# A change to a kernel

A Trainium2 kernel in raw Bass. Each change is traced through the code before it is run; then its result is given, and at the end why.

## The inputs

From the reference program:

~~~python
D_MODEL = 2048
BATCH = 1
SEQ = 256
DEPTH = 1
HEAD_DIM = 64
SWA_Q_HEADS = D_MODEL // (2 * HEAD_DIM)
SWA_KV_HEADS = max(1, SWA_Q_HEADS // 8)
SWA_GROUP = SWA_Q_HEADS // SWA_KV_HEADS
SWA_WINDOW = 128
SWA_BLOCK = 128
MOBA_HEADS = D_MODEL // (2 * HEAD_DIM)
MOBA_BLOCK = 256
MOBA_TOPK = 3
MOBA_Q_CHUNK = 32
N_HEADS = SWA_Q_HEADS + MOBA_HEADS
D_SWA = SWA_Q_HEADS * HEAD_DIM
D_SWA_KV = SWA_KV_HEADS * HEAD_DIM
D_MOBA = MOBA_HEADS * HEAD_DIM
D_MIX = D_SWA + D_MOBA
D_QKV = D_SWA + 2 * D_SWA_KV + 3 * D_MOBA
SPLIT_POINTS = [D_SWA, D_SWA + D_SWA_KV, D_SWA + 2 * D_SWA_KV,
                D_SWA + 2 * D_SWA_KV + D_MOBA, D_SWA + 2 * D_SWA_KV + 2 * D_MOBA]
REL_BUCKETS = 32
REL_MAX_DISTANCE = 2048
N_GROUPS = 4
EXPERTS_PER_GROUP = 8
N_EXPERTS = N_GROUPS * EXPERTS_PER_GROUP
D_EXPERT = 512
EXPERT_TOPK = 2
EPS = 1e-6
NEG = -1e30
SCALE = 1.0 / math.sqrt(HEAD_DIM)
kernel_name = 'hybrid_swa_sink_moba_hmoe_adaln'
_drawn_inputs = setup_inputs
def setup_inputs(seed: int = 0) -> dict:
    key = jax.random.key(seed)
    ks = jax.random.split(key, 20)
    def nrm(k, shape, scale):
        return jax.random.normal(k, shape, jnp.float32) * scale
    d = D_MODEL
    return {
        'x': nrm(ks[0], (BATCH, SEQ, d), 1.0),
        'c': nrm(ks[1], (BATCH, d), 1.0),
        'rel_bias': nrm(ks[2], (REL_BUCKETS, N_HEADS), 0.5),
        'w_ada': nrm(ks[3], (DEPTH, d, 6 * d), 0.5 * d ** -0.5),
        'b_ada': nrm(ks[4], (DEPTH, 6 * d), 0.1),
        'norm1_g': 1.0 + nrm(ks[5], (DEPTH, d), 0.02),
        'norm2_g': 1.0 + nrm(ks[6], (DEPTH, d), 0.02),
        'w_qkv': nrm(ks[7], (DEPTH, d, D_QKV), d ** -0.5),
        'attn_sinks': nrm(ks[8], (DEPTH, SWA_Q_HEADS), 0.5),
        'swa_out_g': 1.0 + nrm(ks[9], (DEPTH, D_SWA), 0.02),
        'moba_out_g': 1.0 + nrm(ks[10], (DEPTH, D_MOBA), 0.02),
        'w_o': nrm(ks[11], (DEPTH, D_MIX, d), D_MIX ** -0.5),
        'w_group': nrm(ks[12], (DEPTH, d, N_GROUPS), d ** -0.5),
        'b_group': nrm(ks[13], (DEPTH, N_GROUPS), 0.01),
        'w_expert_router': nrm(ks[14], (DEPTH, d, N_EXPERTS), d ** -0.5),
        'b_expert_router': nrm(ks[15], (DEPTH, N_EXPERTS), 0.01),
        'w_gate': nrm(ks[16], (DEPTH, N_EXPERTS, d, D_EXPERT), d ** -0.5),
        'w_up': nrm(ks[17], (DEPTH, N_EXPERTS, d, D_EXPERT), d ** -0.5),
        'w_down': nrm(ks[18], (DEPTH, N_EXPERTS, D_EXPERT, d), D_EXPERT ** -0.5),
        'final_g': 1.0 + nrm(ks[19], (d,), 0.02),
    }
def setup_inputs(seed=0):
    import zlib
    import numpy as np
    out = dict(_drawn_inputs(seed))
    spreads = {}
    factors = {'norm1_g': 6.597,
     'norm2_g': 4.979,
     'attn_sinks': 8.0,
     'swa_out_g': 8.0,
     'moba_out_g': 8.0,
     'b_group': 8.0,
     'b_expert_router': 27.238,
     'final_g': 8.372}
    for name, (base, spread) in spreads.items():
        noise = np.random.default_rng([zlib.crc32(name.encode()), seed]).standard_normal(out[name].shape)
        drawn = base * np.exp(spread * noise) if base else spread * noise
        out[name] = __import__('jax').numpy.asarray(drawn.astype(out[name].dtype))
    for name, factor in factors.items():
        out[name] = (out[name] * factor).astype(out[name].dtype)
    return out
~~~

## The kernel

This version passes the check below. Parts that the changes do not touch are left out, as marked.

~~~python
import math
from contextlib import ExitStack
import numpy as np
import concourse.bass as bass
from concourse import mybir
F32 = mybir.dt.float32
I32 = mybir.dt.int32
ALU = mybir.AluOpType
ACT = mybir.ActivationFunctionType
AX = mybir.AxisListType
P = 128
D = 2048
T = 256
H = T // P
KT = D // P
HD = 64
NHA, NHB = 16, 16
NH = NHA + NHB
KVA = 2
# ... lines 20 to 23 left out
E = G * EPG
FE = 512
NR = G + E
SLOTS = 64
# ... lines 28 to 33 left out
CW = 256
QT = 4
QC = QT * P
# ... lines 37 to 39 left out
HALF = D // 2
SH1, SC1, G1, SH2, SC2, G2 = range(6)
# ... lines 42 to 56 left out
C_ID, C_TRI, C_ONE = 0, P, 2 * P
C_IOTA = 3 * P
C_DG = C_IOTA + SLOTS
# ... lines 60 to 62 left out
PAIRS = 2 * T
ROUNDS = T // SLOTS
def constants():
    c = np.zeros((P, C_N + PAIRS), np.float32)
    c[:, C_ID:C_ID + P] = np.eye(P)
    c[:, C_TRI:C_TRI + P] = np.triu(np.ones((P, P)), 1)
    c[:, C_ONE:C_ONE + P] = 1.0
    c[:, C_IOTA:C_IOTA + SLOTS] = np.arange(SLOTS)
    c[:, C_N:C_N + PAIRS] = np.arange(PAIRS)
# ... lines 72 to 82 left out
HALVES = [(G1, 0), (G1, 1), (SC2, 0), (SC2, 1), (SH2, 0), (SH2, 1), (G2, 1), (G2, 0)]
# ... lines 84 to 95 left out
ROW_NO = {row: n + 1 for n, row in enumerate(ROWS)}
SUMS = [0, 1, 2, half_part(0), 3, half_part(1), half_part(2), half_part(3), half_part(4), half_part(5)]
SUM_NO = {u: n + 1 for n, u in enumerate(SUMS)}
def stream_plan():
# ... lines 100 to 134 left out
    add("bias", 0, "bias", NHA)
    add("bias", 1, "bias", NH)
# ... lines 137 to 151 left out
def layer_kernel(nc, x, c, rel_bias, w_ada, b_ada, norm1_g, norm2_g, w_qkv, attn_sinks, swa_out_g,
# ... lines 153 to 166 left out
    with ExitStack() as ctx:
        def sb(name, n, dt=F32):
            return ctx.enter_context(nc.sbuf_tensor(name, [P, n], dt))
        def sem(name):
            return ctx.enter_context(nc.semaphore(name))
        ring = sb("ring", RING * SLOT)
        r12 = sb("r12", 2 * H * D + SLOTS)
        r1, r2 = r12[:, 0:H * D], r12[:, H * D:2 * H * D]
        r3 = sb("r3", H * D)
        W = sb("W", 7424)
# ... lines 177 to 183 left out
        base_i = sb("base_i", ROUNDS * E, I32)
        PS = ctx.enter_context(nc.psum_tensor("PS", [P, 8, 512], F32))
# ... lines 186 to 193 left out
        x1 = r3[:, :].rearrange("p (h n) -> p h n", h=H)
        acc = x1
        hTc = r12[:, 0:KT * PAIRS].rearrange("p (k n) -> p k n", n=PAIRS)
        VW = (KVA + NHB) * HD
        v_sb = W[:, 0:H * VW].rearrange("p (h n) -> p h n", h=H)
        o = H * VW
        kTa = W[:, o:o + 2 * KVA * T].rearrange("p (b t) -> p b t", t=T)
        o += 2 * KVA * T
        L = W[:, o:o + 4 * 384].rearrange("p (b t) -> p b t", b=4)
        PT = W[:, o + 4 * 384:o + 8 * 384].rearrange("p (b t) -> p b t", b=4)
        Ls = [L[:, i] for i in range(4)]
        NL = len(Ls)
        acc_of = [W[:, 6400:6400 + HALF], W[:, 5376:5376 + HALF]]
        rowsA, rowsB = W[:, 6400:6400 + T], W[:, 6400 + T:6400 + 2 * T]
        line = W[0:NH, o:o + 2 * UL]
        relb = W[0:BUCKETS, o + 2 * UL:o + 2 * UL + NH]
        u_sb = W[0:NH, o + 2 * UL + NH:o + 3 * UL + NH]
        vrow = W[:, 4736:4864]
        wr, wrA = (W[:, n:n + KT * NR].rearrange("p (t n) -> p t n", n=NR) for n in (3328, 3904))
        wrB = W[:, 4480:4480 + KT * NR]
        lgT = W[0:NR, 5056:5056 + T]
        abT = W[0:2 * KT, 2688:2688 + P]
        rb, rbs, bw = (W[:, 2816 + NR * i:2816 + NR * (i + 1)] for i in range(3))
        sqt = W[:, 0:4 * T].rearrange("p (b t) -> p b t", t=T)
        sqsum = gysq[:, 2 * T:3 * T]
        RT0 = 2304
        yd = W[:, 0:D]
        EQ = W[:, 2048:2560].rearrange("p (h n) -> p h n", h=H)
        selg = W[:, 3584:4096].rearrange("p (h n) -> p h n", h=H)
        selT = W[:, 4096:4352]
        ex, hid = [W[:, 4352 + T * i:4352 + T * (i + 1)] for i in range(2)]
        hidT = W[:, 5120:5376].rearrange("p (b n) -> p b n", b=2)
        g2b = W[:, 5376:5376 + D]
# ... lines 227 to 233 stand in the diff
        rev = cst[:, C_REV:C_REV + P]
        tri = cst[:, C_TRI:C_TRI + P]
        ones = cst[:, C_ONE:C_ONE + P]
        iota = cst[:, C_IOTA:C_IOTA + SLOTS]
        at = [0]
        def small(n):
            at[0] += n
            assert at[0] <= 665
            return sm[:, at[0] - n:at[0]]
        ssum, rstd = small(H), small(H)
        cT, cE = small(KT), small(KT)
        cols = small(8 * KT)
        g1T, goT, bshT, bscT, g1c, B2n, A2n, g2n = (cols[:, KT * i:KT * (i + 1)] for i in range(8))
        A1, B1, B2, A2 = small(KT), small(KT), small(KT), small(KT)
        BA2 = sm[:, at[0] - 2 * KT:at[0]]
        dmy = small(1)
        sink, nsink = small(NHA), small(NHA)
        nmx, psum_, rden = (small(NH * 2).rearrange("p (h t) -> p h t", t=2) for _ in range(3))
        esink = small(NHA * 2).rearrange("p (h t) -> p h t", t=2)
        part = small(H * 4).rearrange("p (h c) -> p h c", h=H)
        posx, gatex = (small(H * (E + 4)).rearrange("p (h e) -> p h e", h=H) for _ in range(2))
        posm, gates = posx[:, :, 0:E], gatex[:, :, 0:E]
        rt_at = [RT0]
        def rt(*dims):
            n = int(np.prod(dims))
            v = W[:, rt_at[0]:rt_at[0] + n]
# ... lines 260 to 266 left out
        R_in, R_in2, R_o1, R_o2, R_t8 = (rt(H, EPG) for _ in range(5))
        R_gm, R_v1, R_v2, R_m, R_e2, R_w1 = (rt(H) for _ in range(6))
# ... lines 269 to 271 left out
        fgb, sqr = slot(FG)[:, 0:D], r12[:, 0:512]
        x_in, cst_in, small_in, line_in = sem("x_in"), sem("cst_in"), sem("small_in"), sem("line_in")
        c_in, vrow_in, vec_ps, qb_ps = (sem(n) for n in ("c_in", "vrow_in", "vec_ps", "qb_ps"))
        landed = [sem(f"landed{s}") for s in range(RING)]
        pe_chunk = sem("pe_chunk")
        ab_ok, rows_ok, sum_ps, sum_ok = sem("ab_ok"), sem("rows_ok"), sem("sum_ps"), sem("sum_ok")
        tx_ps, xT_ok, wo_ps, x1T_ok, sqx_ok, sqs_ok = (sem(n) for n in ("tx_ps", "xT_ok", "wo_ps", "x1T_ok", "sqx_ok", "sqs_ok"))
        ss_ps, wrA_ok, bw_ok, bw_ps, ab2_ok, ab2_ps, abT_ok, ab_out, ab2_in = (
            sem(n) for n in ("ss_ps", "wrA_ok", "bw_ok", "bw_ps", "ab2_ok", "ab2_ps", "abT_ok", "ab_out", "ab2_in"))
        tk_ps, x1_ok, brow_in, fin_ps, fin_ok, ynA_ok, ynB_ok = (
            sem(n) for n in ("tk_ps", "x1_ok", "brow_in", "fin_ps", "fin_ok", "ynA_ok", "ynB_ok"))
        u_ps, u_ok, u_out = sem("u_ps"), sem("u_ok"), sem("u_out")
        ss_ok, ms_ok, rt_ok, id_ok = sem("ss_ok"), sem("ms_ok"), sem("rt_ok"), sem("id_ok")
        tr_ps, tr_act, tr_dve = sem("tr_ps"), sem("tr_act"), sem("tr_dve")
        aff_act, aff_dve = sem("aff_act"), sem("aff_dve")
        silu_e, silu_c = sem("silu_e"), sem("silu_c")
        qkv_ok = sem("qkv_ok")
        s_ps, lg_ok, p_ok, ysq_ok = sem("s_ps"), sem("lg_ok"), sem("p_ok"), sem("ysq_ok")
        pn_ok, pt_ps, pt_ok, y_ps, y_ok, sq_ok, yss_ps = (sem("pn_ok"), sem("pt_ps"), sem("pt_ok"), sem("y_ps"),
                                                          sem("y_ok"), sem("sq_ok"), sem("yss_ps"))
        yms_ok, yrt_ok = sem("yms_ok"), sem("yrt_ok")
        rw_in = sem("rw_in")
        rl_ps, rl_ok, rt_ps, pos_ps, mem_ok, ge_in, ge_ok, e2_in, e2_ok = (
            sem("rl_ps"), sem("rl_ok"), sem("rt_ps"), sem("pos_ps"), sem("mem_ok"), sem("ge_in"),
# ... lines 296 to 302 stand in the diff
            sem("cnt_ps"), sem("cnt_ok"), sem("base_ps"), sem("base_ok"), sem("gat_ok"), sem("win_ok"),
            sem("pairs_in"), sem("pad_ok"), sem("shift_ok"))
        fg_in = sem("fg_in")
        f_ms, f_rt, f_r, o_ok, o_out = (sem("f_ms"), sem("f_rt"),
                                                    sem("f_r"), sem("o_ok"), sem("o_out"))
        v_ch, a_ch = sem("v_ch"), sem("a_ch")
        def on_ring(eng, kind, i):
            s, _, value = number[kind, i]
            eng.wait_ge(landed[s], value)
            return slot(s)
        def chain(eng, s):
            n = [0]
            def link(ins):
                n[0] += 1
                ins.then_inc(s, 1)
                eng.wait_ge(s, n[0])
            return link
# ... lines 320 to 336 left out
        def _(sp):
            sp.dma_start(cT, c[0].rearrange("(p t) -> p t", t=KT)).then_inc(c_in, 16)
            sp.dma_start(cst[:, :], cst_d[:, 0:C_N]).then_inc(cst_in, 16)
            def first_inputs():
# ... lines 341 to 345 left out
                sp.dma_start(vrow[2 * KT:7 * KT, :],
                             b_ada[0, 0:5 * D].rearrange("(t p) -> t p", p=P)).then_inc(vrow_in, 16)
                sp.dma_start(vrow[7 * KT:8 * KT, :], norm2_g[0].rearrange("(t p) -> t p", p=P)).then_inc(vrow_in, 16)
            def read_by(sp, who, value):
                sp.wait_ge({"pe": pe_chunk, "qkv": qb_ps, "rows": rows_ok, "bias": lg_ok, "x": tx_ps, "wo": wo_ps}[who], value)
# ... lines 351 to 354 left out
            def expert_chunk(e, k, s):
# ... lines 356 to 359 left out
                return (slot(s).rearrange("p (t n) -> p t n", n=D), down_v[e, :, 2 * (k - 4):2 * (k - 4) + 2, :])
# ... lines 361 to 368 left out
            for kind, i, s, _, _ in order:
# ... lines 370 to 375 left out
                if kind == "rows" and i[0] < QT:
                    q, k = i
                    rows4 = here.rearrange("p (t a n) -> p t a n", t=4, a=2)
                    for a in (SH1, SC1):
                        n0 = a * D + q * QC
                        load(s, turn if a == SH1 else 1, rows4[:, :, a], ada_v[:, 4 * k:4 * k + 4, n0:n0 + QC])
                elif kind == "rows":
                    u, k = i
                    pt_, half = HALVES[u - QT]
                    n0 = pt_ * D + half * HALF
                    load(s, turn, here.rearrange("p (t n) -> p t n", t=4), ada_v[:, 4 * k:4 * k + 4, n0:n0 + HALF])
# ... lines 387 to 393 left out
                elif kind == "bias":
# ... lines 395 to 400 left out
                else:
                    g, half = i
                    if g:
                        n0 = 512 * g + CW * half
                        load(s, turn, here.rearrange("p (t n) -> p t n", t=KT), wo_v[:, :, n0:n0 + CW])
# ... lines 406 to 410 left out
            def final_gain():
                sp.dma_start(fgb, bass.AP(final_g.tensor, final_g.offset, [[0, P], [1, D]])).then_inc(fg_in, 16)
# ... lines 413 to 416 left out
            with sp.If(n_over > 0):
                sp.wait_ge(fg_in, 16)
                with sp.Fori(1, ROUNDS) as r:
                    with sp.Fori(0, E // 4) as g:
# ... lines 421 to 425 left out
                sp.wait_ge(pe_chunk, PE0 + ROUNDS * EXP_CHUNKS * E)
                final_gain()
            for k in range(2 * H):
                h, n0 = k // 2, k % 2 * (D // 2)
                sp.wait_ge(o_ok, k + 1)
                sp.dma_start(out_v[:, h, n0:n0 + D // 2], acc[:, h, n0:n0 + D // 2]).then_inc(o_out, 16)
            sp.wait_ge(o_out, 16 * 2 * H)
        @block.gpsimd
        def _(pool):
# ... lines 435 to 437 left out
            nc.gpsimd.memset(r12[:, KT * PAIRS:KT * PAIRS + SLOTS], 0.0).then_inc(pad_ok, 1)
# ... lines 439 to 447 left out
                    nc.gpsimd.tensor_tensor(total, total, sq[:, b % 2 * T:(b % 2 + 1) * T], ALU.add).then_inc(ysq_ok, 1)
                    pool.wait_ge(ysq_ok, b - i)
            for b in range(KT):
                add_square(b)
            pool.wait_ge(y_ok, NH // 2)
            pool.wait_ge(pt_ok, NH)
            pool.wait_ge(y_ps, NH // 2)
            pool.dma_start(wr[:, :, 0:G], w_group[0].rearrange("(t p) n -> p t n", p=P)).then_inc(rw_in, 16)
            pool.dma_start(wr[:, :, G:NR], w_router[0].rearrange("(t p) n -> p t n", p=P)).then_inc(rw_in, 16)
            pool.dma_start(rb[:, 0:G], bass.AP(b_group.tensor, b_group.offset, [[0, P], [1, G]])).then_inc(rw_in, 16)
            pool.dma_start(rb[:, G:NR], bass.AP(b_router.tensor, b_router.offset, [[0, P], [1, E]])).then_inc(rw_in, 16)
            pool.wait_ge(yss_ps, 2)
            pool.dma_start(iota_pairs, cst_d[:, C_N:C_N + PAIRS]).then_inc(pairs_in, 16)
            pool.wait_ge(abT_ok, 1)
            pool.dma_start(m_scr, abT).then_inc(ab_out, 16)
            pool.wait_ge(ab_out, 16)
# ... lines 464 to 482 stand in the diff
                with pool.Fori(1, ROUNDS) as r:
                    with pool.Fori(0, E // 4) as g:
                        windows(r, g)
        @block.scalar
        def _(act):
            A = nc.scalar
            act.wait_ge(c_in, 16)
            A.activation(cE, cT, ACT.Exp, scale=-1.0).then_inc(silu_e, 1)
            act.wait_ge(x_in, 16)
            for h in range(H):
                if h:
                    act.wait_ge(ss_ok, h)
                A.activation(junk, x0[:, h, :], ACT.Square, accum_out=ssum[:, h:h + 1]).then_inc(ss_ok, 1)
            act.wait_ge(ms_ok, 1)
            A.activation(rstd, rstd, ACT.Sqrt).then_inc(rt_ok, 1)
            for i in range(0, KT // 2, 2):
                act.wait_ge(tr_ps, i + 1)
                A.activation(hT[:, 2 * i:2 * i + 2, :], PS[:, i % 4, :].rearrange("p (k t) -> p k t", k=2),
                             ACT.Copy).then_inc(tr_act, 1)
            def affine(q):
# ... lines 503 to 506 left out
                for t in (QT * q, QT * q + 2):
                    A.activation(hT[:, t, :], hT[:, t, :], ACT.Identity, scale=A1[:, t:t + 1],
                                 bias=B1[:, t:t + 1]).then_inc(aff_act, 1)
            affine(0)
            for k in range(4):
                if k == 3:
                    affine(1)
                for b in range(4):
# ... lines 515 to 517 left out
                    if k < 2:
                        A.activation(query(k, b), backwards(ps), ACT.Copy, scale=-SCALE).then_inc(qkv_ok, 1)
                    elif k == 2:
                        act.wait_ge(pad_ok, 3)
                        A.activation(own_half(b, 0), half_rows(ps, 0), ACT.Copy)
                        A.activation(own_half(b, 1), half_rows(ps, 1), ACT.Copy).then_inc(qkv_ok, 1)
                    else:
                        A.activation(value(b), ps, ACT.Copy).then_inc(qkv_ok, 1)
            affine(2)
            affine(3)
            A.activation(dmy, ones[:, 0:1], ACT.Exp)
            act.wait_ge(qb_ps, QT * QB + 1)
            ps = PS[:, 0, :]
            for g in range(KVA):
                for r in range(2):
                    A.activation(kTa[64 * r:64 * r + 64, 2 * g + r, :], ps[64 * g:64 * g + 64, 0:T], ACT.Copy)
            A.activation(v_sb[:, :, 0:P], ps[:, T:2 * T].rearrange("p (h n) -> p h n", h=H), ACT.Copy).then_inc(qkv_ok, 1)
            def exps(h):
                act.wait_ge(lg_ok, h + 1)
                Lh = Ls[h % NL]
                A.activation(Lh[:, 0:T], Lh[:, 0:T], ACT.Exp, bias=nmx[:, h, 0:1], scale=-1.0,
                             accum_out=psum_[:, h, 0:1])
                last = A.activation(Lh[:, T:384], Lh[:, T:384], ACT.Exp, bias=nmx[:, h, 1:2], scale=-1.0,
                                    accum_out=psum_[:, h, 1:2])
                if h < NHA:
                    last = A.activation(esink[:, h, :], nmx[:, h, :], ACT.Exp, bias=sink[:, h:h + 1])
                last.then_inc(p_ok, 1)
            def pt_evac(h):
# ... lines 546 to 548 left out
                A.activation(PT[:, h % 4, :], PS[:, 2 + h % 2, 0:384], ACT.Copy).then_inc(pt_ok, 1)
            def squares(b):
                act.wait_ge(y_ok, b + 1)
                i, n = divmod(b, KT // 2)
                if n == 0:
                    A.activation(ysq[:, i * T:(i + 1) * T], yT[:, b, :], ACT.Square).then_inc(sq_ok, 1)
                else:
                    if b >= 3:
                        act.wait_ge(ysq_ok, b - 2 - (b - 2) // (KT // 2))
                    A.activation(sq[:, b % 2 * T:(b % 2 + 1) * T], yT[:, b, :], ACT.Square).then_inc(sq_ok, 1)
            def x_evac(j):
                act.wait_ge(tx_ps, j + 1)
                A.activation(x1T[:, 2 * j:2 * j + 2, :], PS[:, 7, :].rearrange("p (b t) -> p b t", b=2),
                             ACT.Copy).then_inc(xT_ok, 1)
            act.wait_ge(small_in, 16)
            for h in range(NH + 7):
# ... lines 565 to 572 left out
                if h == NH:
                    A.activation(dmy, dmy, ACT.Sqrt)
                if h == NH + 1:
                    act.wait_ge(yms_ok, 1)
                    A.activation(rowsA, rowsA, ACT.Sqrt).then_inc(yrt_ok, 1)
# ... lines 578 to 580 left out
            A.activation(rowsB, rowsB, ACT.Sqrt).then_inc(yrt_ok, 1)
            for n in range(KT):
                act.wait_ge(x1T_ok, n + 1)
                if n == 0:
                    A.activation(sqsum, x1T[:, n, :], ACT.Square).then_inc(sqx_ok, 1)
                else:
                    if n >= 5:
                        act.wait_ge(sqs_ok, n - 4)
                    A.activation(sqt[:, n % 4, :], x1T[:, n, :], ACT.Square).then_inc(sqx_ok, 1)
            act.wait_ge(ab2_ps, 1)
            A.activation(abT, PS[0:2 * KT, 5, 0:P], ACT.Copy).then_inc(abT_ok, 1)
            act.wait_ge(ms_ok, 2)
            A.activation(rstd, rstd, ACT.Sqrt).then_inc(rt_ok, 1)
            A.activation(dmy, dmy, ACT.Exp)
            act.wait_ge(rl_ps, 1)
            A.activation(lgT, PS[0:NR, 4, 0:T], ACT.Copy).then_inc(rl_ok, 1)
            def tokens_evac(i):
                h, n0 = i // 4, i % 4 * 512
                act.wait_ge(tk_ps, i + 1)
                A.activation(x1[:, h, n0:n0 + 512], PS[:, i % 4, :], ACT.Copy).then_inc(x1_ok, 1)
            for i in range(3):
                tokens_evac(i)
            act.wait_ge(ge_in, 1)
            A.activation(R_ge, R_ge, ACT.Exp).then_inc(ge_ok, 1)
            tokens_evac(3)
            tokens_evac(4)
            act.wait_ge(e2_in, 1)
            A.activation(R_e2, R_e2, ACT.Exp).then_inc(e2_ok, 1)
            tokens_evac(5)
            act.wait_ge(cnt_ps, 1)
            A.activation(cntT, PS[0:E, 6, 0:P], ACT.Copy).then_inc(cnt_ok, 1)
# ... lines 612 to 620 stand in the diff
                A.activation(g2b[:, 512 * b:512 * b + 512], PS[:, 4 + b, :], ACT.Copy).then_inc(fin_ok, 1)
            def selT_evac(p):
                act.wait_ge(st_ps, p + 1)
                A.activation(selT, PS[:, 2, 0:T], ACT.Copy).then_inc(selT_ok, 1)
            def expert_group(q):
                def exp_gate(i):
                    act.wait_ge(pe_chunk, PE0 + 24 * q + GU_END[i])
                    if i:
                        act.wait_ge(hid_ok, 4 * q + i)
                    A.activation(ex, PS[:, i % 2, 0:T], ACT.Exp, scale=-1.0).then_inc(ex_ok, 1)
                def hidT_evac(i):
                    act.wait_ge(hd_ps, 4 * q + i + 1)
                    A.activation(hidT, PS[:, 3, 0:T].rearrange("p (b n) -> p b n", b=2), ACT.Copy).then_inc(hidT_ok, 1)
                exp_gate(0)
                selT_evac(2 * q)
                exp_gate(1)
                hidT_evac(0)
# ... lines 638 to 643 left out
            with act.Fori(0, E // 4) as g:
# ... lines 645 to 647 left out
            with act.If(n_over > 0):
                with act.Fori(1, ROUNDS) as r:
                    with act.Fori(0, E // 4) as g:
                        expert_group(E // 4 * r + g)
                act.wait_ge(acc_ok, 4 * E * ROUNDS + 1)
            for h in range(H):
                for ch in range(4):
                    act.wait_ge(acc_ok, 8 * (E // 2 - 1) + 4 * h + ch + 2)
                    A.activation(sqr, acc[:, h, 512 * ch:512 * ch + 512], ACT.Square,
# ... lines 657 to 659 left out
                A.activation(rstd[:, h:h + 1], rstd[:, h:h + 1], ACT.Sqrt).then_inc(f_r, 1)
        @block.vector
        def _(dve):
            V = nc.vector
            link = chain(dve, v_ch)
            def mean_sq(dst, src, n):
                link(V.tensor_scalar(dst, src, 1.0 / n, EPS, ALU.mult, ALU.add))
# ... lines 667 to 669 left out
            V.tensor_tensor(cT, cT, cE, ALU.mult).then_inc(silu_c, 1)
# ... lines 671 to 673 left out
            def row():
                u, t = ROWS[row_at[0]]
                w = on_ring(dve, "rows", (u, t // 4)).rearrange("p (t n) -> p t n", t=4)[:, t % 4]
                total = acc_of[u in IN_LOW]
                if t == 0:
                    if u in BUFFER_BEFORE:
                        dve.wait_ge(sum_ps, SUM_NO[BUFFER_BEFORE[u]])
                    ins = V.tensor_scalar(total, w, cT[:, 0:1], None, ALU.mult)
                else:
                    dve.wait_ge(rows_ok, ROW_NO[u, t - 1])
                    ins = V.scalar_tensor_tensor(total, w, cT[:, t:t + 1], total, ALU.mult, ALU.add)
                ins.then_inc(rows_ok, 1)
                row_at[0] += 1
            def shift_scale(q):
# ... lines 688 to 692 left out
                V.tensor_tensor(A1[:, ts], A1[:, ts], g1T[:, ts], ALU.mult).then_inc(ab_ok, 1)
# ... lines 694 to 697 left out
                for t in (QT * q + 1, QT * q + 3):
                    V.tensor_scalar(hT[:, t, :], hT[:, t, :], A1[:, t:t + 1], B1[:, t:t + 1], ALU.mult,
                                    ALU.add).then_inc(aff_dve, 1)
            def columns(j):
# ... lines 702 to 707 left out
                if pt_ == SC2:
                    link(V.tensor_tensor(dst, dst, g2n[:, 8 * half:8 * half + 8], ALU.mult))
            def add_part(q, n):
# ... lines 711 to 713 left out
                if k < 2:
                    V.scalar_tensor_tensor(query(k, b), backwards(ps), -SCALE, query(k, b), ALU.mult,
# ... lines 716 to 722 left out
            for _ in range(4):
                row()
            dve.wait_ge(ss_ok, H)
            V.tensor_scalar(rstd, ssum, 1.0 / D, EPS, ALU.mult, ALU.add).then_inc(ms_ok, 1)
            for _ in range(2):
                row()
# ... lines 729 to 731 left out
            for h in range(H):
                V.tensor_scalar(idr[:, h * P:(h + 1) * P], ident, rstd[:, h:h + 1], None, ALU.mult).then_inc(id_ok, 1)
            for _ in range(2):
                row()
            for i in range(1, KT // 2, 2):
                dve.wait_ge(tr_ps, i + 1)
                V.tensor_copy(hT[:, 2 * i:2 * i + 2, :], PS[:, i % 4, :].rearrange("p (k t) -> p k t", k=2)).then_inc(tr_dve, 1)
                row()
                row()
# ... lines 741 to 746 left out
            for q in range(QT):
                if q:
                    dve.wait_ge(qkv_ok, QB * q)
                for n in range(QB):
                    if q:
                        add_part(q, n)
                    for _ in range(EACH[q][n]):
                        row()
# ... lines 755 to 762 left out
            link(V.tensor_scalar(nsink, sink, -1.0, None, ALU.mult))
            def logits(h):
# ... lines 765 to 767 left out
                B = on_ring(dve, "bias", h // 16).rearrange("p (h k) -> p h k", h=16)[:, h % 16, :]
                high = nsink[:, h:h + 1] if h < NHA else HIGH
                Lh = Ls[h % NL]
                V.tensor_tensor_reduce(out=Lh[:, 0:T], in0=PS[:, h % 2, 0:T], in1=B, scale=1.0, scalar=high,
                                       op0=ALU.add, op1=ALU.min, accum_out=nmx[:, h, 0:1])
                V.tensor_tensor_reduce(out=Lh[:, T:384], in0=PS[:, h % 2, T:384], in1=B[:, P:T], scale=1.0,
                                       scalar=high, op0=ALU.add, op1=ALU.min, accum_out=nmx[:, h, 1:2]).then_inc(lg_ok, 1)
            def normalise(h):
# ... lines 776 to 780 left out
                V.tensor_scalar(Lh[:, 0:T], Lh[:, 0:T], rden[:, h, 0:1], None, ALU.mult)
                V.tensor_scalar(Lh[:, T:384], Lh[:, T:384], rden[:, h, 1:2], None, ALU.mult).then_inc(pn_ok, 1)
# ... lines 783 to 785 left out
            for h in range(NH + 6):
                if h == NH:
                    dve.wait_ge(yss_ps, 1)
                    V.tensor_scalar(rowsA, PS[:, 6, 0:T], 1.0 / (NHA * HD), EPS, ALU.mult, ALU.add).then_inc(yms_ok, 1)
# ... lines 790 to 795 left out
            def normal_y(b, scale, ok):
                V.scalar_tensor_tensor(yT[:, b, :], yT[:, b, :], goT[:, b:b + 1], scale, ALU.mult, ALU.mult).then_inc(ok, 1)
# ... lines 798 to 802 left out
            V.tensor_scalar(rowsB, PS[:, 6, T:2 * T], 1.0 / (NHA * HD), EPS, ALU.mult, ALU.add).then_inc(yms_ok, 1)
# ... lines 804 to 807 left out
            def residual(g):
                for n in range(4 * g, 4 * g + 4):
                    dve.wait_ge(wo_ps, n + 1)
                    dve.wait_ge(xT_ok, n // 2 + 1)
                    V.scalar_tensor_tensor(x1T[:, n, :], PS[:, n % 4, 0:T], g1c[:, n:n + 1],
                                           x1T[:, n, :], ALU.mult, ALU.add).then_inc(x1T_ok, 1)
# ... lines 814 to 818 left out
            for g in range(4):
# ... lines 820 to 822 left out
                for _ in range(KT):
                    row()
                if g == 2:
                    columns(4)
                if g == 3:
                    columns(5)
                    bw_t = wrB.rearrange("p (e t) -> p t e", t=KT)
                    link(V.tensor_tensor(bw_t, wr, B2n.unsqueeze(2).to_broadcast([P, KT, NR]), ALU.mult))
                    V.reduce_sum(bw, wrB.rearrange("p (e t) -> p e t", t=KT), axis=AX.X).then_inc(bw_ok, 1)
                residual(g)
                if g == 1:
                    columns(3)
                    dve.wait_ge(rw_in, 64)
                    V.tensor_tensor(wrA, wr, A2n.unsqueeze(2).to_broadcast([P, KT, NR]), ALU.mult).then_inc(wrA_ok, 1)
# ... lines 837 to 839 left out
            V.tensor_scalar(rstd, PS[:, 7, 0:H], 1.0 / D, EPS, ALU.mult, ALU.add).then_inc(ms_ok, 1)
# ... lines 841 to 845 left out
            for h in range(H):
                link(V.scalar_tensor_tensor(R_lg[:, h], PS[:, 5, h * NR:(h + 1) * NR], rstd[:, h:h + 1], rbs, ALU.mult, ALU.add))
            def first_largest(dst, val, desc, n, top, tmp):
                link(V.reduce_max(top, val, axis=AX.X))
                link(V.tensor_tensor(tmp, val, top.unsqueeze(2).to_broadcast([P, H, n]), ALU.is_equal))
                link(V.tensor_tensor(tmp, tmp, desc.unsqueeze(1).to_broadcast([P, H, n]), ALU.mult))
# ... lines 852 to 856 left out
            for h in range(H):
                link(V.tensor_tensor(R_x[:, h], R_lg[:, h, G:NR].rearrange("p (g e) -> p g e", g=G),
                                     R_goh[:, h].unsqueeze(2).to_broadcast([P, G, EPG]), ALU.mult))
# ... lines 860 to 862 left out
            link(V.scalar_tensor_tensor(R_in2, R_o1, -HIGH, R_in, ALU.mult, ALU.add))
# ... lines 864 to 866 left out
            def by_group(dst, val):
                for h in range(H):
                    ins = V.tensor_tensor(dst[:, h].rearrange("p (g e) -> p g e", g=G),
                                          R_goh[:, h].unsqueeze(2).to_broadcast([P, G, EPG]),
                                          val[:, h].unsqueeze(1).to_broadcast([P, G, EPG]), ALU.mult)
# ... lines 872 to 879 left out
            link(V.tensor_tensor(R_w1, R_w1, R_gm, ALU.mult))
            link(V.tensor_tensor(R_e2, R_e2, R_w1, ALU.mult))
            link(V.tensor_tensor(R_o1, R_o1, R_w1.unsqueeze(2).to_broadcast([P, H, EPG]), ALU.mult))
            link(V.tensor_tensor(R_o2, R_o2, R_e2.unsqueeze(2).to_broadcast([P, H, EPG]), ALU.mult))
# ... lines 884 to 886 left out
            link(V.scalar_tensor_tensor(posm, PS[:, 7, 0:H * E].rearrange("p (h e) -> p h e", h=H), 1.0, R_mem,
                                        ALU.add, ALU.mult))
            link(V.tensor_scalar(posm, posm, -1.0, None, ALU.add))
            link(V.reduce_max(R_m[:, 0:1], PS[:, 7, H * E:(H + 1) * E], axis=AX.X))
            link(V.tensor_scalar(R_m[:, 1:2], R_m[:, 0:1], float(SLOTS), None, ALU.is_gt))
# ... lines 892 to 896 left out
            link(V.tensor_tensor(R_dst, R_dst, R_mem, ALU.mult))
# ... lines 898 to 901 left out
            for h in range(H):
                link(V.tensor_scalar(selc[:, h], iota_pairs, R_d1[:, h:h + 1], None, ALU.is_equal))
                link(V.scalar_tensor_tensor(selc[:, h], iota_pairs, R_d2[:, h:h + 1], selc[:, h], ALU.is_equal, ALU.max))
                V.tensor_scalar(selc[:, h], selc[:, h], rstd[:, h:h + 1], None, ALU.mult).then_inc(gat_ok, 1)
            for r in range(ROUNDS):
                V.tensor_scalar(base_i[:, E * r:E * (r + 1)], first, float(SLOTS * r), float(PAIRS), ALU.add,
                                ALU.min).then_inc(base_ok, 1)
            dve.wait_ge(routed, 1)
            def build_sel(g, n):
                shape = [P, 4, SLOTS]
# ... lines 912 to 916 left out
                for h in range(H):
                    gt4 = gatex[:, h, bass.ds(4 * g, 4)].unsqueeze(2).to_broadcast(shape)
                    V.tensor_tensor(selg[:, h].rearrange("p (e s) -> p e s", e=4),
                                    EQ[:, h].rearrange("p (e s) -> p e s", e=4), gt4, ALU.mult).then_inc(sel_ok, 1)
# ... lines 921 to 925 left out
                    V.tensor_tensor(a, a, PS[:, 6 + k % 2, :], ALU.add).then_inc(acc_ok, 1)
            def silu_up(g, i):
                dve.wait_ge(ex_ok, 4 * g + i + 1)
                V.tensor_scalar_add(ex, ex, 1.0).then_inc(silu_st, 1)
                dve.wait_ge(silu_st, 12 * g + 3 * i + 1)
                V.reciprocal(ex, ex).then_inc(silu_st, 1)
                dve.wait_ge(silu_st, 12 * g + 3 * i + 2)
                V.tensor_tensor(ex, ex, PS[:, i % 2, 0:T], ALU.mult).then_inc(silu_st, 1)
                dve.wait_ge(silu_st, 12 * g + 3 * i + 3)
                if i:
                    dve.wait_ge(hd_ps, 4 * g + i)
                V.tensor_tensor(hid, ex, PS[:, i % 2, T:2 * T], ALU.mult).then_inc(hid_ok, 1)
            def result(g, i):
                dve.wait_ge(pe_chunk, PE0 + 24 * g + DN_END[i])
                ydv = yd.rearrange("p (i q n) -> p i q n", i=2, q=2)
                g2v = g2b.rearrange("p (i q n) -> p i q n", i=2, q=2)
                for q in range(2):
# ... lines 943 to 957 stand in the diff
                silu_up(q, 0)
                silu_up(q, 1)
                result(q, 0)
                silu_up(q, 2)
                result(q, 1)
                acc_add(2 * q)
                silu_up(q, 3)
                result(q, 2)
                dve.wait_ge(st_ps, 2 * q + 2)
                build_sel(g + 1, n + 1)
                result(q, 3)
                acc_add(2 * q + 1)
            with dve.Fori(0, E // 4) as g:
                expert_group(g, g, g)
            n_over = dve.value_load(ovi[0:1, 0:1], min_val=0, max_val=1)
            with dve.If(n_over > 0):
                with dve.Fori(1, ROUNDS) as r:
                    V.tensor_scalar(posx, posx, -float(SLOTS), None, ALU.add).then_inc(shift_ok, 1)
                    dve.wait_ge(shift_ok, r)
                    build_sel(0, (E // 4 + 1) * r)
                    with dve.Fori(0, E // 4) as g:
# ... lines 979 to 981 left out
            for h in range(H):
                dve.wait_ge(f_ms, 4 * h + 4)
                link(V.reduce_sum(ssum[:, h:h + 1], part[:, h, 0:4], axis=AX.X))
                V.tensor_scalar(rstd[:, h:h + 1], ssum[:, h:h + 1], 1.0 / D, EPS, ALU.mult, ALU.add).then_inc(f_rt, 1)
                dve.wait_ge(f_r, h + 1)
                link(V.reciprocal(rstd[:, h:h + 1], rstd[:, h:h + 1]))
                for n0 in (0, D // 2):
                    a = acc[:, h, n0:n0 + D // 2]
                    V.scalar_tensor_tensor(a, a, rstd[:, h:h + 1], fgb[:, n0:n0 + D // 2], ALU.mult, ALU.mult).then_inc(o_ok, 1)
        @block.tensor
        def _(pe):
            mm = nc.tensor.matmul
            pe.wait_ge(line_in, 32)
            mm(PS[0:NH, 7, 0:UL], relb, line[:, 0:UL], start=True, stop=True).then_inc(u_ps, 1)
            def transposes():
                for i in range(KT // 2):
# ... lines 998 to 1001 left out
                    for r in range(2):
                        t = 2 * i + r
                        for h in range(H):
                            last = mm(PS[:, i % 4, r * T + h * P:r * T + (h + 1) * P],
# ... lines 1006 to 1009 left out
            mm(PS[:, 5, 0:8 * KT], vrow, ident, start=True, stop=True).then_inc(vec_ps, 1)
# ... lines 1011 to 1013 left out
            def column_sums(u):
# ... lines 1015 to 1018 left out
                for j in range(2 * QT):
                    last = mm(PS[:, bank, 384 + j:384 + j + 1], total[:, j * P:(j + 1) * P], ones[:, 0:1], start=True, stop=True)
# ... lines 1021 to 1024 left out
            for q in range(QT):
                pe.wait_ge(aff_act, 2 * q + 2)
                pe.wait_ge(aff_dve, 2 * q + 2)
                for k in range(4):
# ... lines 1029 to 1035 left out
                    for b in range(4):
# ... lines 1037 to 1040 left out
                        if k < 3:
                            for sub in range(2):
                                for t in range(QT):
                                    last = mm(ps[:, sub * T:(sub + 1) * T], w[:, t, (2 * b + sub) * P:(2 * b + sub + 1) * P],
                                              hT[:, QT * q + t, :], start=(t == 0), stop=(t == QT - 1))
                        else:
                            h, n0 = b // 2, b % 2 * 512
                            for t in range(QT):
                                last = mm(ps, hT[:, QT * q + t, h * P:(h + 1) * P], w[:, t, n0:n0 + 512],
# ... lines 1050 to 1053 left out
            for t in range(KT):
                mm(PS[:, 0, 0:T], w[:, t, 0:P], hT[:, t, :], start=(t == 0), stop=(t == KT - 1))
            for h in range(H):
                for t in range(KT):
                    last = mm(PS[:, 0, T + h * P:T + (h + 1) * P], hT[:, t, h * P:(h + 1) * P], w[:, t, P:2 * P],
# ... lines 1059 to 1062 left out
            def scores(h):
# ... lines 1064 to 1066 left out
                mm(PS[:, h % 2, 0:T], qT[:, h // 2, P:T], k, start=True, stop=True)
                mm(PS[:, h % 2, T:384], qT[:, h // 2, 0:P], k[:, 0:P], start=True, stop=True).then_inc(s_ps, 1)
# ... lines 1069 to 1075 left out
            def values(b):
# ... lines 1077 to 1079 left out
                for (q0, pk, half, st, sp_) in ((P, 0, 0, True, False), (P, 1, 1, False, True), (0, 2, 0, True, True)):
                    for r in range(2):
                        h = 2 * b + r
                        n0 = (h // (NHA // KVA)) * HD if h < NHA else KVA * HD + (h - NHA) * HD
                        last = mm(PS[64 * r:64 * r + 64, 4 + b % 2, q0:q0 + P], v_sb[:, half, n0:n0 + HD],
# ... lines 1085 to 1096 left out
            def square_sum(i):
                pe.wait_ge(sq_ok, KT // 2 * i + 1)
                pe.wait_ge(ysq_ok, (KT // 2 - 1) * (i + 1))
                mm(PS[:, 6, i * T:(i + 1) * T], ones, ysq[:, i * T:(i + 1) * T], start=True, stop=True).then_inc(yss_ps, 1)
# ... lines 1101 to 1111 left out
            def router_part(n):
                pe.wait_ge(x1T_ok, n + 1)
                return mm(PS[0:NR, 4, 0:T], wrA[:, n, :], x1T[:, n, :], start=(n == 0), stop=(n == KT - 1))
            for half in range(2):
                w = on_ring(pe, "wo", (0, half)).rearrange("p (t n) -> p t n", t=KT // 2)
                for b in range(4):
                    for t in range(KT // 2):
                        if b == 0:
                            pe.wait_ge((ynA_ok, ynB_ok)[half], t + 1)
                        last = mm(PS[:, b, 0:T], w[:, t, b * P:(b + 1) * P], yT[:, KT // 2 * half + t, :],
# ... lines 1122 to 1130 left out
            for g in range(1, 4):
                for half in range(2):
                    w = on_ring(pe, "wo", (g, half)).rearrange("p (t n) -> p t n", t=KT)
                    for b in range(2):
                        n = 4 * g + 2 * half + b
                        pe.wait_ge(x1T_ok, n - 3)
                        for k in range(KT):
                            last = mm(PS[:, n % 4, 0:T], w[:, k, b * P:(b + 1) * P], yT[:, k, :],
# ... lines 1139 to 1147 left out
            mm(PS[:, 6, 0:NR], ones, bw, start=True, stop=True).then_inc(bw_ps, 1)
# ... lines 1149 to 1153 left out
            for h in range(H):
                last = mm(PS[:, 7, h:h + 1], sqsum[:, h * P:(h + 1) * P], ones[:, 0:1], start=True, stop=True)
# ... lines 1156 to 1165 left out
            for h in range(H):
                last = mm(PS[:, 5, h * NR:(h + 1) * NR], lgT[:, h * P:(h + 1) * P], ident[0:NR, 0:NR], start=True, stop=True)
            last.then_inc(rt_ps, 1)
            for i in range(1, 6):
                turn_tokens(i)
            pe.wait_ge(mem_ok, 1)
            mm(PS[0:E, 6, 0:P], R_mem[:, 0], ones, start=True, stop=False)
            mm(PS[0:E, 6, 0:P], R_mem[:, 1], ones, start=False, stop=True).then_inc(cnt_ps, 1)
            mm(PS[:, 7, 0:E], tri, R_mem[:, 0], start=True, stop=True)
            mm(PS[:, 7, E:2 * E], tri, R_mem[:, 1], start=True, stop=False)
            mm(PS[:, 7, E:2 * E], ones, R_mem[:, 0], start=False, stop=True)
            mm(PS[:, 7, 2 * E:3 * E], ones, R_mem[:, 0], start=True, stop=False)
            mm(PS[:, 7, 2 * E:3 * E], ones, R_mem[:, 1], start=False, stop=True).then_inc(pos_ps, 1)
            pe.wait_ge(cnt_ok, 1)
            mm(PS[:, 5, 0:E], cntT, tri[0:E, 0:E], start=True, stop=True).then_inc(base_ps, 1)
            turn_tokens(6)
            turn_tokens(7)
# ... lines 1183 to 1195 stand in the diff
                return s
            def scatter(p):
                pe.wait_ge(selT_ok, p + 1)
                pe.wait_ge(yd_ok, 4 * p + 4)
                for k in range(8):
                    h, ch = k // 4, k % 4
                    pe.wait_ge(acc_ok, 8 * p + max(1, k))
                    mm(PS[:, 6 + k % 2, :], selT[:, h * P:(h + 1) * P], yd[:, 512 * ch:512 * ch + 512],
                       start=True, stop=True).then_inc(sc_ps, 1)
            def sel_transpose(p, pi):
                for h in range(H):
                    last = nc.tensor.transpose(PS[:, 2, h * P:(h + 1) * P], selg[:, h, pi * P:(pi + 1) * P], ident)
                last.then_inc(st_ps, 1)
            def gate_up(g, i):
                pe.wait_ge(win_ok, 4 * g + i + 1)
                for half in range(2):
                    s = chunk_at(g, GU_AT[i] + 2 * half)
                    chunk_at(g, GU_AT[i] + 2 * half + 1)
                    w = ring[:, s * SLOT:(s + 2) * SLOT].rearrange("p (m t n) -> p m t n", m=2, n=FE)
                    for t in range(KT // 2):
                        k = half * (KT // 2) + t
                        for j in range(2):
                            last = mm(PS[64 * j:64 * j + 64, i % 2, :].rearrange("p (m n) -> p m n", m=2),
# ... lines 1219 to 1221 left out
            def expert_group(g, n):
# ... lines 1223 to 1227 left out
                def down(i):
# ... lines 1229 to 1231 left out
                    for j in range(2):
                        w = slot(chunk_at(g, DN_AT[i] + j)).rearrange("p (b n) -> p b n", b=2)
                        for b in range(2):
                            for i2 in range(2):
                                for q in range(2):
                                    ch = 2 * i2 + q
                                    last = mm(PS[64 * q:64 * q + 64, 4 + i2, :], hidT[:, b, 64 * j:64 * j + 64],
                                              w[:, b, 512 * ch:512 * ch + 512], start=(j + b == 0), stop=(j + b == 2))
                        last.then_inc(pe_chunk, 1)
                pe.wait_ge(sel_ok, 2 * n + 2)
                sel_transpose(2 * g, 0)
                gate_up(g, 1)
                hid_transpose(0)
                down(0)
                gate_up(g, 2)
                hid_transpose(1)
                down(1)
                gate_up(g, 3)
                hid_transpose(2)
                scatter(2 * g)
                sel_transpose(2 * g + 1, 1)
                down(2)
                hid_transpose(3)
# ... lines 1255 to 1265 stand in the diff
                expert_group(g, g)
                gate_up(g + 1, 0)
            expert_group(E // 4 - 1, E // 4 - 1)
            pe.wait_ge(routed, 1)
            n_over = pe.value_load(ovi[0:1, 0:1], min_val=0, max_val=1)
            with pe.If(n_over > 0):
                with pe.Fori(1, ROUNDS) as r:
                    gate_up(E // 4 * r, 0)
                    with pe.Fori(0, E // 4 - 1) as g:
                        expert_group(E // 4 * r + g, (E // 4 + 1) * r + g)
                        gate_up(E // 4 * r + g + 1, 0)
                    expert_group(E // 4 * r + E // 4 - 1, (E // 4 + 1) * r + E // 4 - 1)
_INS = ['x', 'c', 'rel_bias', 'w_ada', 'b_ada', 'norm1_g', 'norm2_g', 'w_qkv', 'attn_sinks', 'swa_out_g',
        'moba_out_g', 'w_o', 'w_group', 'b_group', 'w_expert_router', 'b_expert_router', 'w_gate', 'w_up',
        'w_down', 'final_g']
def kernel(**inputs):
# ... lines 1282 to 1298 left out
~~~

## The check

Each version is built for the chip and then run in the instruction-level simulator with its race detector on. The run must end, and the outputs must be finite and agree with the reference within bounds. A version can fail by a data race, a semaphore race, a deadlock, NaN or inf, wrong values, a read of memory that it has not written, or a refusal by the build. The simulator fills memory that was never written with NaN and refuses most reads of bytes that still belong to an earlier tile.

## Change 1, to the kernel above

~~~diff
--- before.py
+++ after.py
@@ -227,7 +227,7 @@
         junk = W[:, 0:D]
         hE = [v.rearrange("p (k n) -> p k n", n=SLOTS) for v in (gysq[:, :], W[:, 2560:3584])]
         iota_pairs = gysq[:, 0:PAIRS]
-        brow = W[0:1, 0:D]
+        brow = [W[0:1, 1152:2176], W[0:1, 4096:5120]]
         selc = W[:, 0:2 * PAIRS].rearrange("p (h n) -> p h n", h=H)
         cntT = W[0:E, 2 * PAIRS:2 * PAIRS + P]
         ident = cst[:, C_ID:C_ID + P]
@@ -296,7 +296,7 @@
             sem("ge_ok"), sem("e2_in"), sem("e2_ok"))
         routed = sem("routed")
         eq_ok, sel_ok = sem("eq_ok"), sem("sel_ok")
-        ga_ps, hg_act, hg_dve = sem("ga_ps"), sem("hg_act"), sem("hg_dve")
+        gf_ps, ga_ps, hg_act, hg_dve = sem("gf_ps"), sem("ga_ps"), sem("hg_act"), sem("hg_dve")
         ex_ok, silu_st, hid_ok, hd_ps, hidT_ok = sem("ex_ok"), sem("silu_st"), sem("hid_ok"), sem("hd_ps"), sem("hidT_ok")
         st_ps, selT_ok, yd_ok, sc_ps, acc_ok = sem("st_ps"), sem("selT_ok"), sem("yd_ok"), sem("sc_ps"), sem("acc_ok")
         cnt_ps, cnt_ok, base_ps, base_ok, gat_ok, win_ok, pairs_in, pad_ok, shift_ok = (
@@ -464,19 +464,26 @@
             flat = m_scr.rearrange("(s t) p -> s (t p)", s=2)
             for i in range(2):
                 pool.dma_start(BA2[:, KT * i:KT * (i + 1)], flat[i].rearrange("(p t) -> p t", t=KT)).then_inc(ab2_in, 16)
-            def windows(r, g):
-                for i in range(4):
+            def windows(r, g, i0=0, i1=4):
+                for i in range(i0, i1):
                     first = pool.value_load(base_i[0:1, bass.ds(E * r + 4 * g + i, 1)], min_val=0, max_val=PAIRS)
                     free = GU_END[i - 2] if i > 1 else GU_END[i + 2] - 24
                     pool.wait_ge(pe_chunk, PE0 + EXP_CHUNKS * E * r + 24 * g + free)
                     span = bass.AP(hTc.tensor, hTc.offset + first, [list(hTc.ap[0]), [PAIRS, KT], [1, SLOTS]])
                     nc.gpsimd.tensor_copy(hE[i % 2], span).then_inc(win_ok, 1)
             pool.wait_ge(pad_ok, 3)
+            pool.wait_ge(gat_ok, H)
+            for i in range(2):
+                n0 = G2 * D + i * HALF
+                pool.dma_start(brow[i], b_ada[0:1, n0:n0 + HALF]).then_inc(brow_in, 16)
             pool.wait_ge(base_ok, ROUNDS)
             pool.wait_ge(hg_act, KT // 2)
             pool.wait_ge(hg_dve, KT // 2)
-            pool.dma_start(brow, b_ada[0:1, G2 * D:(G2 + 1) * D]).then_inc(brow_in, 16)
-            with pool.Fori(0, E // 4) as g:
+            windows(0, 0, 0, 1)
+            pool.wait_ge(hg_act, KT)
+            pool.wait_ge(hg_dve, KT)
+            windows(0, 0, 1, 4)
+            with pool.Fori(1, E // 4) as g:
                 windows(0, g)
             n_over = pool.value_load(ovi[0:1, 0:1], min_val=0, max_val=1)
             with pool.If(n_over > 0):
@@ -612,9 +619,13 @@
             tokens_evac(6)
             tokens_evac(7)
             act.wait_ge(ab2_in, 32)
+            act.wait_ge(gf_ps, 1)
+            for t in range(KT // 2):
+                A.activation(hTc[:, t, 0:SLOTS], PS[:, 4, t * SLOTS:(t + 1) * SLOTS], ACT.Identity, scale=A2[:, t:t + 1],
+                             bias=B2[:, t:t + 1]).then_inc(hg_act, 1)
             for t in range(0, KT, 2):
                 act.wait_ge(ga_ps, t + 1)
-                A.activation(hTc[:, t, :], PS[:, t % 4, :], ACT.Identity, scale=A2[:, t:t + 1],
+                A.activation(hTc[:, t, SLOTS:PAIRS], PS[:, 4 + t % 4, SLOTS:PAIRS], ACT.Identity, scale=A2[:, t:t + 1],
                              bias=B2[:, t:t + 1]).then_inc(hg_act, 1)
             act.wait_ge(fin_ps, 1)
             for b in range(4):
@@ -943,15 +954,21 @@
                     rows = slice(64 * q, 64 * q + 64)
                     V.tensor_tensor(ydv[64 * (i % 2):64 * (i % 2) + 64, :, q, :], PS[rows, 4:6, :],
                                     g2v[rows, :, q, :], ALU.mult).then_inc(yd_ok, 1)
+            for _ in range(4):
+                row()
+            dve.wait_ge(ab2_in, 32)
+            dve.wait_ge(gf_ps, 2)
+            for t in range(KT // 2, KT):
+                V.tensor_scalar(hTc[:, t, 0:SLOTS], PS[:, 6, (t - KT // 2) * SLOTS:(t - KT // 2 + 1) * SLOTS],
+                                A2[:, t:t + 1], B2[:, t:t + 1], ALU.mult, ALU.add).then_inc(hg_dve, 1)
+            for _ in range(4):
+                row()
             build_sel(0, 0)
             for t in range(1, KT, 2):
                 row()
-                row()
                 dve.wait_ge(ga_ps, t + 1)
-                if t == 1:
-                    dve.wait_ge(ab2_in, 32)
-                V.tensor_scalar(hTc[:, t, :], PS[:, t % 4, :], A2[:, t:t + 1], B2[:, t:t + 1], ALU.mult,
-                                ALU.add).then_inc(hg_dve, 1)
+                V.tensor_scalar(hTc[:, t, SLOTS:PAIRS], PS[:, 4 + t % 4, SLOTS:PAIRS], A2[:, t:t + 1], B2[:, t:t + 1],
+                                ALU.mult, ALU.add).then_inc(hg_dve, 1)
             assert row_at[0] == len(ROWS)
             dve.wait_ge(fin_ok, 4)
             def expert_group(g, q, n):
@@ -1183,13 +1200,24 @@
             pe.wait_ge(x1_ok, KT // 2)
             pe.wait_ge(gat_ok, H)
             for t in range(KT):
-                if t >= 4:
-                    pe.wait_ge((hg_act, hg_dve)[t % 2], t // 2 - 1)
                 for h in range(H):
-                    last = mm(PS[:, t % 4, :], x1[:, h, t::KT], selc[:, h], start=(h == 0), stop=(h == H - 1))
-                last.then_inc(ga_ps, 1)
-            pe.wait_ge(hg_act, KT // 2)
-            pe.wait_ge(hg_dve, KT // 2)
+                    last = mm(PS[:, 4 + t // (KT // 2) * 2, t % (KT // 2) * SLOTS:(t % (KT // 2) + 1) * SLOTS],
+                              x1[:, h, t::KT], selc[:, h, 0:SLOTS], start=(h == 0), stop=(h == H - 1))
+                if t % (KT // 2) == KT // 2 - 1:
+                    last.then_inc(gf_ps, 1)
+            def gather_rest():
+                pe.wait_ge(base_ok, ROUNDS)
+                pe.wait_ge(hg_act, KT // 2)
+                pe.wait_ge(hg_dve, KT // 2)
+                for t in range(KT):
+                    if t >= 4:
+                        pe.wait_ge((hg_act, hg_dve)[t % 2], KT // 2 + t // 2 - 1)
+                    for h in range(H):
+                        last = mm(PS[:, 4 + t % 4, SLOTS:PAIRS], x1[:, h, t::KT], selc[:, h, SLOTS:PAIRS],
+                                  start=(h == 0), stop=(h == H - 1))
+                    last.then_inc(ga_ps, 1)
+                pe.wait_ge(hg_act, KT)
+                pe.wait_ge(hg_dve, KT)
             def chunk_at(g, m):
                 s = (S0 + m) % RING
                 pe.wait_ge(landed[s], BEFORE[s] + 16 * (1 + (S0 + m) // RING) + 48 * g)
@@ -1255,11 +1283,12 @@
                 down(3)
                 scatter(2 * g + 1)
             gate_up(0, 0)
+            gather_rest()
             pe.wait_ge(rows_ok, len(ROWS))
-            pe.wait_ge(brow_in, 16)
+            pe.wait_ge(brow_in, 32)
             for b in range(4):
                 mm(PS[:, 4 + b, :], ones, g2b[:, 512 * b:512 * b + 512], start=True, stop=False)
-                last = mm(PS[:, 4 + b, :], ones[0:1, :], brow[:, 512 * b:512 * b + 512], start=False, stop=True)
+                last = mm(PS[:, 4 + b, :], ones[0:1, :], brow[b // 2][:, 512 * (b % 2):512 * (b % 2) + 512], start=False, stop=True)
             last.then_inc(fin_ps, 1)
             pe.wait_ge(fin_ok, 4)
             with pe.Fori(0, E // 4 - 1) as g:
~~~

### Trace

1. The hunks, in order:
 - `brow` goes from W[0:1, 0:2048] to two pieces, W columns 1152:2176 and 4096:5120, on partition 0.
 - A semaphore `gf_ps` is added.
 - Pool: `windows` gains bounds. The bias DMA becomes two, issued after `gat_ok` >= H. Window 0 is copied after `hg_*` >= 8, windows 1 to 3 after `hg_*` >= 16, and the loop starts at 1.
 - ScalarE: 8 activations from bank 4 into hTc columns 0:64, then the even t from banks 4 to 7 into columns 64:512.
 - VectorE: 4 rows, 8 tensor_scalar from bank 6, 4 rows, `build_sel(0, 0)`, then the odd t.
 - TensorE: the first gather goes to banks 4 and 6; `gather_rest` follows `gate_up(0, 0)`; `brow_in` is 32 and the bias operand is `brow[b // 2]`.

2. Semaphore counts. `gf_ps`: PS[:, 4 + t // 8 * 2] gives bank 4 for t = 0..7 and bank 6 for t = 8..15, with increments at t = 7 and t = 15. ScalarE waits for 1 and VectorE for 2, which matches. `hg_act` makes 8 + 8 = 16 increments and `hg_dve` 8 + 8 = 16. In `gather_rest`, t = 4 waits `hg_act` >= 8 + 2 - 1 = 9, the even activation of t = 0 on the same bank 4. t = 5 waits `hg_dve` >= 9, which is t = 1 on bank 5. t = 15 waits `hg_dve` >= 14, the sixth odd one, t = 11, on bank 7. The counts close.

3. PSUM banks. Can the first gather collide with earlier readers? Bank 4 held the router logits. ScalarE reads them under `rl_ok`, and VectorE's routing that ends in `gat_ok` depends on them. Bank 6 held the counts; `pe.wait_ge(cnt_ok, 1)` comes earlier on TensorE. Bank 7 is read for `posm` before `gat_ok`, and bank 5's base result is covered by `base_ok` >= ROUNDS in `gather_rest`. ScalarE reads bank 4 while TensorE writes bank 6, so the banks differ. `gather_rest` returns to banks 4 and 6 only after both `hg_*` >= 8. `gate_up(0, 0)` uses bank 0, whose token copies ended under `x1_ok` >= 8. The bias matmuls on banks 4 to 7 follow `hg_*` >= 16. Each start/stop group of the two gathers and of the bias matmuls finishes before the next opens in its bank, so the zero region that the Trainium skill's PSUM page describes clears nothing still accumulating there.

4. Window 0 before the rest. Expert 0's base is an exclusive prefix (`tri` has diagonal offset 1), so `first` = 0 and the span is columns 0:64 of each of the 16 rows of 512. The second-phase writes are columns 64:512 and do not touch these bytes. Windows 1 to 3 wait for `hg_*` >= 16. hE[0] covers `iota_pairs`, but VectorE's last use comes before `base_ok`. `win_ok` is 1 after window 0, which lets `gate_up(0, 0)` run and then `gather_rest`. Pool's second wait is therefore not circular.

5. Rows. Old: 8 trips of 2 = 16. New: 4 + 4 + 8 = 16, so the assert holds. Could the eight delayed rows keep ring slots that `gate_up(0, 0)` needs? VectorE consumes 9 rows before `ga_ps` >= 2, and that needs four expert chunks landed. RING and the load order stand in left-out lines, so this remains undecided.

6. The new `brow` addresses, second piece: W 4096:5120 on partition 0. selT is 4096:4352, ex 4352:4608, hid 4608:4864. ScalarE first writes ex and selT after `fin_ps`, and VectorE's silu follows `fin_ok` >= 4, so both come after the bias read. lgT at 5056:5312 was read by TensorE before `rt_ps`, which precedes `gat_ok`. wrA and wrB were consumed before the routing. This piece is free.

7. First piece: 1152:2176. selc is 0:1024 and cntT is 1024:1152, so its start abuts cntT exactly. At its end, `EQ = W[:, 2048:2560]`, with h = 0 at 2048:2304. Overlap: 2048:2176, 128 columns on partition 0, which are `brow[0]` elements 896:1024. The old `brow` ended at 2048, exactly where EQ begins.

8. Is the overlap live? The selg product in `build_sel` reads `EQ[:, h]` over all 128 partitions and 256 columns. Its fill stands in the left-out lines 912 to 916, but the printed read alone touches the overlap. `build_sel(0, 0)` now runs on VectorE after `gf_ps` >= 2 and eight rows. The DMA into `brow[0]` is issued by Pool after `pad_ok` and `gat_ok` >= H.

9. Does anything order the two? The only printed wait on `brow_in` is TensorE's `pe.wait_ge(brow_in, 32)`, after `gather_rest`. VectorE's waits ahead of `build_sel` are `ab2_in`, `gf_ps` and the row waits; `gf_ps` comes from matmuls that need only `x1_ok` and `gat_ok`, not the DMA. Pool in turn waits for nothing that `build_sel` finishes before it issues. The Trainium skill's DMA page says data has landed only once the full completion increment has arrived; VectorE never learns of it here. The DMA write and VectorE's EQ access are unordered in both directions.

10. What follows in value? If the DMA lands first and EQ is then filled, selection values replace `brow[0][896:1024]`. TensorE reads that piece after `rows_ok` == len(ROWS), which VectorE reaches only after `build_sel`, so the G2 bias is corrupted. If the DMA lands during `build_sel`, bias values enter EQ and therefore selg. Neither order gives a sound program.

11. Weighing: the counts, banks, window split and second bias piece close, and the ring question cannot be settled. The address overlap exists on every schedule, and with no wait between the DMA and VectorE the race detector should report it before outputs are compared. Wrong values would be the secondary effect. The forecast is a data race on W partition 0, columns 2048:2176.

Verdict before the run: it fails with a data race (chance of passing: 4 in 100).

### Result

The version failed with a data race.

~~~text
RaceCondition: Single-core race (core 0)
WRITE(W) without proper synchronization with prior op WRITE(W) that updates brow_in to 16, but this WRITE only waited on brow_in >= 0. The prior op is SDMA packets on SWDGE queue 0 (qPoolDynamic) engines 0,1,2,3,4,5,6,7,8,9,10,11,12,13,14,15 (#12 on engine 0).
Prior Instruction I-873 :  PL DMACopy wait:S[gat_ok]>=2 out=[dt.float32@W_set+1152:[[7424, 1], [64, 16], [1, 64]]] in=[dt.float32@in_b_ada_set+10240:[[64, 16], [1, 1], [1, 64]]] queue=qPoolDynamic mode=Copy oob_is_err=True cce_op=AluOpType.bypass single_packet=False ant_dge_precooked=False  update:S[brow_in]+=16
Current Instruction I-3182 : DVE TensorTensor out=[dt.float32@W_set+2048:[[7424, 128], [1, 256]]] in=[dt.float32@sm_set+493:[[665, 128], [1, 4], [0, 64]], dt.float32@cst_set+384:[[588, 128], [0, 4], [1, 64]]] op=AluOpType.is_equal  update:S[eq_ok]++1
~~~

## Trying a fix

Step 7 found this overlap. I-873 writes `brow[0]` from W+1152 for 16 x 64 elements, to 2176; I-3182 writes EQ from W+2048 and saw only `brow_in` >= 0. One cure is to end the piece by 2048. Starting it at 1024 reuses `cntT`, whose contents are already consumed, without delaying `build_sel`.

~~~diff
--- before.py
+++ after.py
@@ -228,5 +228,5 @@
         hE = [v.rearrange("p (k n) -> p k n", n=SLOTS) for v in (gysq[:, :], W[:, 2560:3584])]
         iota_pairs = gysq[:, 0:PAIRS]
-        brow = [W[0:1, 1152:2176], W[0:1, 4096:5120]]
+        brow = [W[0:1, 1024:2048], W[0:1, 4096:5120]]
         selc = W[:, 0:2 * PAIRS].rearrange("p (h n) -> p h n", h=H)
         cntT = W[0:E, 2 * PAIRS:2 * PAIRS + P]
~~~

The piece now fills 1024:2048, between `selc` and EQ, and still holds 1024 elements. The new overlap is `cntT`: TensorE reads it for `base_ps`, and the destinations behind `gat_ok` likely need that result, so Pool's `gat_ok` wait should cover it; the connecting lines are left out. Ring order and the detector's view of window 0 beside the column 64:512 writes remain as hidden risks. Both look sound, so a pass is likely. Chance of passing: 86 in 100.

The patched version passed the check.

The pass confirms that a first piece ending at column 2048 removes the reported race; the patched version was not run on a chip. The patch cures the fault, and the early bias DMA and split gather are kept. That the contents of `cntT` are "already consumed" when the DMA is issued is stated flatly in the try's cause, but the link from `base_ps` to `gat_ok` stands in left-out lines, as its forecast says. The window split was not tested alone.

## Why change 1 failed

It is the race detector's rule; the Trainium skill's DMA page agrees that only the full increment shows that the data has landed. Before the change no wait was needed between these two: `brow` ended at column 2048, where EQ begins.

A chip would be harmed on some timings: EQ can overwrite bias that TensorE reads later, or bias can land in EQ before the selg product (not run).

The trace in hindsight. Steps 7 to 9 decided it: they derived the exact columns and the missing wait. The message also shows the EQ fill that step 8 had to leave to unprinted lines.

Step 1 is false in "the even t from banks 4 to 7": `4 + t % 4` gives even t only banks 4 and 6.

Step 5's "eight delayed rows" is loose: eight rows stand in the last loop, but by the step's own count nine of the sixteen precede the wait for `ga_ps` >= 2, so seven are behind it.

Step 10 is false in "Neither order gives a sound program" as an exhaustive claim: a DMA that lands after the selg product has read EQ and before TensorE's bias read damages neither.

Step 5's ring doubt rested on left-out lines; the patched version, with the same row schedule, ran to its end in the simulator.

To carry over. When a staging buffer is moved inside a shared scratch tensor and its DMA is issued earlier, compute both ends of the new range against every view of that tensor live until its last read, and check that each overlapping access is ordered against the DMA, for example because the DMA is issued only after a wait, direct or through a chain, that shows the access finished, as for the reads of `cntT` in the patch, or because the access starts only after a wait, direct or through a chain, for the DMA's full count and, if it is a write, only after the buffer's last read too.
